# A change to a kernel

A Trainium2 kernel in raw Bass. Each change is traced through the code before it is run; then its result is given, and at the end why.

## The inputs

From the reference program:

~~~python
D_MODEL = 1024
BATCH = 1
SEQ = 256
DEPTH = 1
DEC_BATCH = 8
DEC_SEQ = 8
PAST_LEN = 1024
PAGE_SIZE = 128
HEAD_DIM = 64
NSA_HEADS = D_MODEL // 128
NSA_KV_GROUPS = 2
NSA_REP = NSA_HEADS // NSA_KV_GROUPS
CMP_BLOCK = 32
CMP_STRIDE = 16
CMP_HIDDEN = 2 * HEAD_DIM
SEL_BLOCK = 64
N_SEL = 16
WINDOW = 512
DIFF_HEADS = D_MODEL // 256
DIFF_DV = 2 * HEAD_DIM
ROT_DIM = HEAD_DIM // 4
ROPE_THETA = 500000.0
N_EXPERTS = 32
TOP_K = 4
D_FF = D_MODEL
SWIGLU_LIMIT = 7.0
SWIGLU_ALPHA = 1.702
RMS_EPS = 1e-5
Q_BLOCK = 128
SEL_Q_BLOCK = 32
EXPERT_BLOCK = 128
FORCE_BONUS = 1e4
SCALE = HEAD_DIM ** -0.5
Q_NSA_W = NSA_HEADS * HEAD_DIM
KV_NSA_W = 2 * NSA_KV_GROUPS * HEAD_DIM
GATE_NSA_W = 3 * NSA_HEADS
Q_DIFF_W = DIFF_HEADS * 2 * HEAD_DIM
V_DIFF_W = DIFF_HEADS * DIFF_DV
IN_COLS = Q_NSA_W + 3 * KV_NSA_W + GATE_NSA_W + 2 * Q_DIFF_W + V_DIFF_W + 2 * D_MODEL
kernel_name = 'nsa_diffattn_gated_moe_step'
~~~

The reference program's inputs, by name, type and shape:

~~~text
x_prompt: float32 [1, 256, 1024]
x_sample: float32 [8, 8, 1024]
cache_cmp_kv: float32 [1, 80, 128, 2, 2, 64]
cache_sel_kv: float32 [1, 80, 128, 2, 2, 64]
state_win_kv: float32 [1, 8, 512, 2, 2, 64]
cache_diff_k: float32 [1, 80, 128, 4, 2, 64]
cache_diff_v: float32 [1, 80, 128, 4, 128]
page_table: int32 [8, 8]
norm_mix: float32 [1, 1024]
w_in: float32 [1, 1024, 4888]
cmp_pe: float32 [1, 2, 32, 64]
w_cmp1: float32 [1, 2, 2048, 128]
w_cmp2: float32 [1, 2, 128, 64]
diff_lambda: float32 [1, 4, 64]
diff_subln: float32 [1, 128]
w_br_nsa: float32 [1, 512, 1024]
w_br_diff: float32 [1, 512, 1024]
w_out: float32 [1, 1024, 1024]
norm_ffn: float32 [1, 1024]
w_router: float32 [1, 1024, 32]
b_router: float32 [1, 32]
w_gate_up: float32 [1, 32, 1024, 2048]
b_gate_up: float32 [1, 32, 2048]
w_down: float32 [1, 32, 1024, 1024]
b_down: float32 [1, 32, 1024]
norm_final: float32 [1024]
~~~

## The kernel

This version passes the check below. Parts that the changes do not touch are left out, as marked.

~~~python
import numpy as np
import concourse.bass as bass
from concourse import mybir
from contextlib import ExitStack
F32 = mybir.dt.float32
BF16 = mybir.dt.bfloat16
I32 = mybir.dt.int32
U32 = mybir.dt.uint32
ALU = mybir.AluOpType
ACT = mybir.ActivationFunctionType
AX = mybir.AxisListType.X
SP, POOL = mybir.EngineType.SP, mybir.EngineType.Pool
D = 1024
KD = D // 128
SEQ = 256
NB, NT = 8, 8
NS = NB * NT
NTOK = SEQ + NS
ROWS = (128, 128, NS)
# ... lines 20 to 31 left out
NE, TOPK, DFF = 32, 4, 1024
# ... lines 33 to 39 left out
BS = 64
NBLK_OVER = 20
NBLK = NE + NBLK_OVER
# ... lines 43 to 94 left out
        at, where = 0, {}
# ... lines 96 to 100 left out
class Steps:
    def __init__(self, eng, own, primed=()):
        self.eng, self.default, self.base, self.last = eng, own, {}, None
        self.n = {s.name: 1 for s in primed}
    def __call__(self, ins, sem=None):
        sem = sem or self.default
        self.n[sem.name] = self.n.get(sem.name, 0) + 1
        ins.then_inc(sem, 1)
        self.last = (sem, self.n[sem.name])
    def own(self):
        sem, n = self.last
        self.eng.wait_ge(sem, self.base.get(sem.name, 0) + n)
    def enter(self, i, per, first=0):
# ... lines 114 to 121 left out
        self.base, self.last = {}, None
def build(nc, io, const_a, at_a, const_b, at_b):
    ctx = ExitStack()
    with ctx:
        sem = lambda name: ctx.enter_context(nc.semaphore(name))
        arena = ctx.enter_context(nc.sbuf_tensor("arena", [128, 53200], F32))
        PS = ctx.enter_context(nc.psum_tensor("PS", [128, 8 * 512], F32))
        def at(off, *dims):
            n = int(np.prod(dims))
            v = arena[:, off:off + n]
            if len(dims) == 2:
                return v.rearrange("p (a b) -> p a b", b=dims[1])
            if len(dims) == 3:
                return v.rearrange("p (a b c) -> p a b c", b=dims[1], c=dims[2])
            if len(dims) == 4:
                return v.rearrange("p (a b c d) -> p a b c d", b=dims[1], c=dims[2], d=dims[3])
            return v
        def bank(k, n=512, off=0):
            return PS[:, 512 * k + off:512 * k + off + n]
# ... lines 141 to 203 left out
        def load(eng, name, dst, src, **kw):
# ... lines 205 to 207 left out
            eng.dma_start(dst, src, **kw).then_inc(loaded[name][0], 16)
        def arrived(eng, name):
            eng.wait_ge(loaded[name][0], loaded[name][1])
# ... lines 211 to 259 left out
        def gates_stored(eng, n):
            eng.wait_ge(gate_stored[n % 2], sum(32 if gate_unit(m)[1] == 2 else 16 for m in range(n % 2, n + 1, 2)))
# ... lines 262 to 269 left out
        def out_done(eng, n, sems=tp_out):
            eng.wait_ge(sems[0], n // 2 + 1)
            if n >= 1:
                eng.wait_ge(sems[1], (n + 1) // 2)
# ... lines 274 to 313 left out
        def past(eng, s, n):
            eng.wait_ge(s, n + 1)
# ... lines 316 to 335 left out
        FIRST_KEYS = tuple(range(-NPAGE, 0))
# ... lines 337 to 342 left out
        def groups_out(e, i, n, final=False):
            first = sum(group_engine(m) == e for m in FIRST_KEYS)
# ... lines 345 to 348 left out
        def group_out(eng, i, name, final=False):
# ... lines 350 to 352 left out
        def l_out_done(eng, i, n, final=False):
# ... lines 354 to 363 left out
        def cmp_pages(eng, pages, i, b, these=range(NPAGE), first=False):
            cmp_d = io["cache_cmp_kv"][0].rearrange("n p c g d -> n p (c g d)")
            for pg in these:
                if pg % RUN == 0 and (b or not first):
                    eng.wait_ge(cmp_turned, i * 4 + (2 * b - 1 + pg // RUN) if not first else pg // RUN + 1)
                eng.dma_start(in_runs(cmp_raw, pg // RUN, pg % RUN),
                              cmp_d[bass.ds(pages[pg], 1)].rearrange("a (n r k) f -> (a r) n k f", r=4, k=RUN)).then_inc(cmp_in[pg // RUN], 16)
        def win_pages(eng, i):
            win_d = io["state_win_kv"][0].rearrange("n p c g d -> n p (c g d)")
            for b in range(2):
                eng.dma_start(win_raw[:, b], win_d[bass.ds(2 * i + b, 1)].rearrange("a (p r) n -> (a p) r n", r=RUN)).then_inc(win_in[b], 16)
# ... lines 375 to 409 left out
        def pool_attention(pool, st):
# ... lines 411 to 425 left out
            for n in range(12):
# ... lines 427 to 436 left out
                else:
                    for h in range(2):
                        pool.dma_start(gate_pre[0:NS, c0 + 256 * h:c0 + 256 * h + 256], gate_stage[n % 2][64 * h:64 * h + 64, 0:256]).then_inc(gate_stored[n % 2], 16)
# ... lines 440 to 649 left out
        def l_evac(eng, st, i, name, copy, final=False, n=None):
# ... lines 651 to 709 left out
        def act_attention(act, st):
# ... lines 711 to 715 left out
            def turn(i, final):
                def ev(*names):
                    for name in names:
                        if not (final and name[:2] == "nk"):
                            assert group_engine(group_at(name, final), final) == 0, name
                            l_evac(act, st, i, name, copy, final)
                def exp(k, turn_k, out, src, sums):
                    act.wait_ge(l_nmx, i * EXPS + turn_k)
                    st(nc.scalar.activation(out, src, ACT.Exp, bias=smx[:, k:k + 1], scale=SCALE, accum_out=sums), l_exp)
# ... lines 725 to 742 left out
                st(nc.scalar.activation(sqj, osq, ACT.Square, accum_out=lsum[:, 5:6]), l_sq)
# ... lines 744 to 763 left out
        def dve_attention(dve, st):
# ... lines 765 to 771 left out
            def turn(i, final):
                def ev(*names):
                    for name in names:
                        if not (final and name[:2] == "nk"):
                            assert group_engine(group_at(name, final), final) == 1, name
# ... lines 777 to 785 left out
                newd = const("newd", NB // 2, NS)[:, bass.ds(i, 1), :].rearrange("p a n -> p (a n)")
# ... lines 787 to 805 left out
                st(V.scalar_tensor_tensor(imp, imp, lcf[:, 5:6], const("blk"), ALU.is_equal, ALU.mult))
# ... lines 807 to 809 left out
                st(V.tensor_scalar(dropm, const("blk_of"), lcf[:, 6:7], NEG, ALU.is_equal, ALU.mult))
# ... lines 811 to 820 left out
                st(V.tensor_tensor(lhalf, const("half"), lcf[:, 3:4].to_broadcast([128, 2]), ALU.mult))
                past(dve, l_sc, i * SCORES + SC_NSA)
                st.own()
                newn = const("newn", NB // 2, NS)[:, bass.ds(i, 1), :].rearrange("p a n -> p (a n)")
# ... lines 825 to 828 left out
                st(V.tensor_tensor(old, old, drop.unsqueeze(2).to_broadcast([128, 16, 16, RUN]), ALU.add))
# ... lines 830 to 862 left out
                st(V.scalar_tensor_tensor(osm.rearrange("p (a d) -> p a d", a=2), pv_nsa[:, 2].unsqueeze(1).to_broadcast([128, 2, 64]), lcf[:, 0:1],
                                          onrm[:, 0:64].unsqueeze(1).to_broadcast([128, 2, 64]), ALU.mult, ALU.add), l_osm)
# ... lines 865 to 880 left out
        lgt = alloc(3)
        gsig = at(27136, 3, 2 * D)
        x5 = at(33280, 3, D)
        mT = at(36352, KD, NTOK)
        bias16 = at(24576, 1536).bitcast(BF16)
        CONST_B = 40448
# ... lines 887 to 899 stand in the diff
            nonlocal zo
            zo += int(np.prod(dims))
            assert zo <= 53200, zo
            return at(zo - int(np.prod(dims)), *dims)
# ... lines 904 to 911 stand in the diff
        etmp = at(zo - 24 * NE, NBLK_OVER, NE)
        dtmp_at = zo - 12 * NE
        pair_cmp = at(dtmp_at, 12, NBLK // 2 - 1)
        rank1, rk, nb = zalloc(3, NE), zalloc(128), zalloc(128)
        cc, ncol, nr, ovb = zalloc(1), zalloc(1), zalloc(NE), zalloc(NE + 1)
        qq, qa, qb_ = zalloc(3, NE), zalloc(3, NE), zalloc(3, NE)
        ebf, novp, dest = zalloc(NBLK), zalloc(1), zalloc(3, TOPK)
# ... lines 919 to 930 stand in the diff
        ones16, lower16, msk16 = (zalloc(n // 2).bitcast(BF16) for n in (128, 128, 3 * NE))
        def dispatch_const(name, *dims):
            off, n = at_b[name]
            return at(CONST_B + off, *(dims or (n,)))
        br_full, m_done, z_full, x2_done = (sem(n) for n in ("br_full", "m_done", "z_full", "x2_done"))
        m_tp, m_out = sem("m_tp"), [sem("m_out_act"), sem("m_out_dve")]
        sq_done, var5, root5, hn_ready = (sem(n) for n in ("sq_done", "var5", "root5", "hn_ready"))
        lg_full, gt_in, gt_exp, msk_ready, rk_full, nb_ready, ov_full = (
            sem(n) for n in ("lg_full", "gt_in", "gt_exp", "msk_ready", "rk_full", "nb_ready", "ov_full"))
        blocks_ready, hot_ready = sem("blocks_ready"), sem("hot_ready")
        gsig_ready = sem("gsig_ready")
        pool_clear, marks_ready = sem("pool_clear"), sem("marks_ready")
        bias_ready = sem("bias_ready")
# ... lines 944 to 950 stand in the diff
                             "a_tp", "a_out", "yb_full", "y_ready"))
        comb_full, comb_added, spread_ready = sem("comb_full"), sem("comb_added"), sem("spread_ready")
        sq8, var8, root8, out_ready, out_stored = (sem(n) for n in ("sq8", "var8", "root8", "out_ready", "out_stored"))
        dx, sum_ready = sem("dve_experts_own"), sem("sum_ready")
        primed += [x_tp, yb_full, a_out, a_ready, y_ready, spread_ready]
        comb = [PS[:, 512 * b:512 * b + 1024].rearrange("p (a n) -> p a n", n=512) for b in (6, 2)]
# ... lines 957 to 959 left out
        T_ORDER = (0, 2, 1)
# ... lines 961 to 971 left out
        def m_out_done(eng, n):
            eng.wait_ge(m_out[0], n // 2 + 1)
            if n >= 1:
                eng.wait_ge(m_out[1], (n + 1) // 2)
        wgu = io["w_gate_up"][0].rearrange("e (p k) n -> e p k n", k=KD)
        wdn = io["w_down"][0].rearrange("e (h p k) n -> e p h k n", h=2, k=4)
# ... lines 978 to 984 stand in the diff
            w_nsa = io["w_br_nsa"][0].rearrange("(g r d) n -> g d r n", g=2, r=4)
            w_dif = io["w_br_diff"][0].rearrange("(k p) n -> p k n", p=128)
            for c in range(2):
                sp.wait_ge(l_hid, 2 * PAIRS_OF_SEQ - 1 + c)
                for g in range(2):
                    load(sp, "br", br_n[64 * g:64 * g + 64, 2 * c:2 * c + 2], w_nsa[g, :, 2 * c:2 * c + 2])
                for k in (c, c + 2):
                    load(sp, "br", br_d[:, k], w_dif[:, k])
                if c == 0:
# ... lines 994 to 996 left out
                    load(sp, "gates0", gsig[0:ROWS[0], 0], gate_pre[0:ROWS[0], 0:2 * D])
            past(sp, l_sc, PAIRS_OF_SEQ * SCORES)
            for t in (1, 2):
                load(sp, f"gates{t}", gsig[0:ROWS[t], t], gate_pre[0:ROWS[t], 2 * D * t:2 * D * t + 2 * D])
# ... lines 1001 to 1004 left out
            load(sp, "late", gffn, io["norm_ffn"].rearrange("a (p k) -> p (a k)", k=KD))
            load(sp, "late", gffn_kp, io["norm_ffn"].rearrange("a (k p) -> p (a k)", p=128), allow_slow_non_contiguous=True)
            load(sp, "late", wr, io["w_router"][0].rearrange("(k p) e -> p k e", p=128))
            load(sp, "late", rb, io["b_router"].to_broadcast([128, NE]))
            load(sp, "late", nfin, io["norm_final"].rearrange("(a n) -> a n", a=1).to_broadcast([128, D]))
            for s in range(3):
                load(sp, "bias", b32[32 * s:32 * s + 32, 0:2 * D], io["b_gate_up"][0])
                load(sp, "bias", b32[32 * s:32 * s + 32, 2 * D:3 * D], io["b_down"][0])
            for t in range(3):
# ... lines 1014 to 1029 stand in the diff
                    sp.wait_ge(e_used, i * 12 + (c - 7))
                    gate_up_weights(sp, first, c)
                for h in range(2):
                    sp.wait_ge(e_used, i * 12 + (h - 9))
                    down_weights(sp, late, 1, h)
                for c in range(4):
                    sp.wait_ge(e_used, i * 12 + (c - 1))
                    gate_up_weights(sp, second, c)
                for h in range(2):
                    sp.wait_ge(e_used, i * 12 + (h - 3))
                    down_weights(sp, first, 0, h)
            for c in range(4):
                sp.wait_ge(e_used, 5 + c)
                gate_up_weights(sp, 2, c)
            for h in range(2):
                sp.wait_ge(e_used, 9 + h)
                down_weights(sp, 2, 0, h)
            for c in range(4):
                sp.wait_ge(e_used, 11 + c)
                gate_up_weights(sp, 3, c)
            def pair_weights_as_freed(i, first, second):
                for c in range(4):
                    sp.wait_ge(e_used, i * 12 + (c - 7))
                    gate_up_weights(sp, first, c)
                for h in range(2):
                    sp.wait_ge(e_used, i * 12 + (h - 3))
                    down_weights(sp, first, 0, h)
                for c in range(4):
                    sp.wait_ge(e_used, i * 12 + (c - 1))
                    gate_up_weights(sp, second, c)
            def second_down(i, second):
                for h in range(2):
                    sp.wait_ge(e_used, i * 12 + (h + 3))
# ... lines 1063 to 1077 left out
            for h, k0, k1, landed in ((0, 0, 2, down_in[1][0]), (0, 2, 4, end_in[0]), (1, 0, 2, down_in[1][1]), (1, 2, 3, end_in[1]), (1, 3, 4, end_in[2])):
                if k0 == 0:
                    sp.wait_ge(e_used, more * 12 + (6 * NE - 9 + h))
                sp.dma_start(down_w[1][h][:, k0:k1], expert_rows(wdn[last, :, h, k0:k1, :], last)).then_inc(landed, 16)
# ... lines 1082 to 1086 left out
        def pool_moe(pool, st):
# ... lines 1088 to 1090 left out
            def bias_rows(u, b):
                G.tensor_copy(bsel[u][0:96], b.to_broadcast([96, BS])).then_inc(bias_row[u], 1)
# ... lines 1093 to 1101 left out
        def pe_merge(pe):
            def tp(n, items):
                if n >= 2:
                    pe.wait_ge(m_out[n % 2], n // 2)
                for src, col in items:
                    r, c = src.shape[0], src.free_size()
                    last = nc.tensor.transpose(bank(n % 2)[0:c, col:col + r], src, ident[0:r, 0:r])
                last.then_inc(m_tp, 1)
# ... lines 1110 to 1118 left out
            def out_proj(v, ks=range(KD)):
                if 0 in ks:
                    m_out_done(pe, 2 * (v // 2) + 1)
                for k in ks:
                    for v2 in ((v,) if v < 4 else (4, 5)):
                        t, nh = V3[v2]
                        r, p = ROWS[t], 64 * (v2 - 4) if v2 > 4 else 0
                        last = nc.tensor.matmul(bank(Z_BANK[v])[p:p + r], mT[:, k, 128 * t:128 * t + r], w_out[:, k, 512 * nh:512 * nh + 512], start=(k == 0), stop=(k == KD - 1))
                if KD - 1 in ks:
                    last.then_inc(z_full, 1)
            def x2_t(t, half):
                j, r = T_ORDER.index(t), ROWS[t]
                pe.wait_ge(x2_done, 2 * j + (half + 1 if t == 1 else 2))
                tp(6 + 2 * j + half, [(x5[0:r, t, 128 * k:128 * k + 128], r * (k % 4)) for k in range(4 * half, 4 * half + 4)])
            def logits(t, half):
# ... lines 1134 to 1140 stand in the diff
            rank = lambda t: bank(3 if t % 2 else 2)[:, NE * t:NE * t + NE]
            def ranks(t, s):
                return nc.tensor.matmul(rank(t), (lower16 if s == t else ones16)[0:ROWS[s]], mask(s), start=(s == 0), stop=(s == t))
            def total(s):
                return nc.tensor.matmul(rank(3), ones16[0:ROWS[s]], mask(s), start=(s == 0), stop=(s == 1))
            def count(s):
                return nc.tensor.matmul(bank(3)[0:NE, 128:129], mask(s), ones16[0:ROWS[s], 0:1], start=(s == 0), stop=(s == 1))
            def first_pick(t, ks=range(KD)):
                pe.wait_ge(hn_ready, T_ORDER.index(t) + 1)
                pe.wait_ge(pick_ready, T_ORDER.index(t) + 1)
                for k in ks:
                    last = nc.tensor.matmul(bank(4 + k // 4)[:, 128 * (k % 4):128 * (k % 4) + 128], hn[t][0:ROWS[t], 128 * k:128 * k + 128], pick[0:ROWS[t], t],
# ... lines 1153 to 1188 left out
            out_proj(3, range(7, KD))
# ... lines 1190 to 1192 left out
            first_pick(0, range(4, KD))
# ... lines 1194 to 1196 left out
            for s in T_ORDER:
                ranks(1, s)
            for s in T_ORDER:
                total(s)
            for s in T_ORDER:
# ... lines 1202 to 1206 left out
                nc.tensor.matmul(bank(7)[:, 0:NE], nb[0:NE], dispatch_const("before")[0:NE], start=True, stop=True)
# ... lines 1208 to 1213 left out
            def picked(p):
                pe.wait_ge(pick_ready, p + 3)
                for t in range(3):
                    for h in range(2):
                        last = nc.tensor.matmul(bank(h), pick[0:ROWS[t], t], hn[t][0:ROWS[t], 512 * h:512 * h + 512], start=(t == 0), stop=(t == 2))
                last.then_inc(pick_full, 1)
            def rows_t(p):
                for k in range(KD):
                    if k % 4 == 0:
                        pe.wait_ge(hg_ready, p * 2 + (k // 4 - 1))
                    last = nc.tensor.transpose(bank(k // 4)[:, 128 * (k % 4):128 * (k % 4) + 128], hg[:, 128 * k:128 * k + 128], ident)
                last.then_inc(x_tp, 1)
            def slot_marks():
# ... lines 1227 to 1242 stand in the diff
                        between[k]()
                pe.wait_ge(bias_row[u], i + 1)
                for role in range(2):
                    for h in range(2):
                        last = nc.tensor.matmul(bank(2 + role + 2 * u)[64 * h:64 * h + 64], bsel[u][0:96, 0:BS],
                                                bias16[0:96, D * role + 512 * h:D * role + 512 * h + 512], start=False, stop=True)
# ... lines 1249 to 1254 left out
            def down(i, u, between=None, final=False):
                past(pe, a_out, i * 2 + (u + 1))
                for c in range(KD):
                    if c % 4 == 0:
                        pe.wait_ge(down_in[u][c // 4], i * 16 + (IN_BASE + 16))
                    if final and c in (2, 6, 7):
                        n = (2, 6, 7).index(c)
# ... lines 1262 to 1265 left out
                    if c % 4 == 3:
                        last.then_inc(e_used, 1)
                    if c == 3 and between:
                        between()
                for h in range(2):
                    last = nc.tensor.matmul(bank(6 + u)[64 * h:64 * h + 64], bsel[u][0:96, 0:BS], bias16[0:96, 2 * D + 512 * h:2 * D + 512 * h + 512],
# ... lines 1272 to 1321 left out
        def act_merge(act, st):
            A = nc.scalar.activation
            for v, (t, nh) in enumerate(V3):
# ... lines 1325 to 1327 left out
                st(A(gv, gv, ACT.Sigmoid), gsig_ready)
            nc.scalar.activation(ssf[:, 8:9], ident[:, 0:1], ACT.Sqrt)
            def evac(n, dst):
                r = dst.free_size() // 4
                act.wait_ge(m_tp, n + 1)
                st(A(dst, bank(0)[:, 0:4 * r].rearrange("p (k n) -> p k n", k=4), ACT.Copy), m_out[0])
# ... lines 1334 to 1347 stand in the diff
                square(t, x5[0:r, t, 512 * (t == 1):D], ssf[0:r, t:t + 1])
# ... lines 1349 to 1355 stand in the diff
            st(A(gt, gt, ACT.Exp), gt_exp)
            def picked_out(p):
                act.wait_ge(pick_full, p)
                past(act, x_tp, p)
                for h in range(2):
                    A(hg[:, 512 * h:512 * h + 512], bank(h), ACT.Copy).then_inc(hg_ready, 1)
            def sigmoid(i, u):
                act.wait_ge(g1_ready, i * 2 + (u + 1))
                A(sg1, g1, ACT.Sigmoid, scale=ALPHA).then_inc(sg_ready, 1)
            def acts_out(i, u):
                act.wait_ge(a_tp, i * 2 + (u + 1))
                if not isinstance(i, int):
                    past(act, yb_full, i * 2 + (u - 1))
                A(aT[u], bank(2 + 2 * u).rearrange("p (k n) -> p k n", k=4), ACT.Copy).then_inc(a_out, 1)
            def rows_y(i, u):
                past(act, yb_full, i * 2 + (u + 1))
                if u == 0 and not (isinstance(i, int) and i == 0):
                    act.wait_ge(comb_full, i * 3)
                A(ypair[64 * u:64 * u + 64, 0:512], bank(6 + u)[0:64], ACT.Copy)
                A(ypair[64 * u:64 * u + 64, 512:D], bank(6 + u)[64:128], ACT.Copy).then_inc(y_ready, 1)
            nc.scalar.activation(ssf[:, 8:9], ident[:, 0:1], ACT.Sigmoid)
            sigmoid(0, 0)
            act.wait_ge(m_tp, 13)
            st(A(slot_tg.rearrange("p q c -> p (q c)"), bank(7)[:, 0:NBLK], ACT.Copy), m_out[0])
# ... lines 1380 to 1401 left out
            nc.scalar.activation(ssf[:, 8:9], ident[:, 0:1], ACT.Sqrt)
            past(act, yb_full, end * 2 + 2)
            A(ypair[64:128, 0:512], bank(7)[0:64], ACT.Copy).then_inc(y_ready, 1)
            def square(k):
                act.wait_ge(sum_ready, k + 1)
                if k < 2:
                    t = LAST_TILES[k]
                    r = ROWS[t]
                    st(A(sqf[t][0:r], x5[0:r, t], ACT.Square, accum_out=ssf[0:r, t:t + 1]), sq8)
                else:
                    n0 = slice(512 * (k - 2), 512 * (k - 1))
                    st(A(sqf[1][:, n0], x5[:, 1, n0], ACT.Square, accum_out=ssf[:, 6:7] if k == 2 else ssf[:, 1:2]), sq8)
            def root(t):
                r = ROWS[t]
                act.wait_ge(var8, LAST_TILES.index(t) + 1)
                st(A(ssf[0:r, 3 + t:4 + t], ssf[0:r, 3 + t:4 + t], ACT.Sqrt), root8)
# ... lines 1418 to 1424 left out
        def dve_merge(dve, st):
            V = nc.vector
            def merge(v):
# ... lines 1428 to 1432 left out
                gd = gsig[0:r, t, D + 512 * nh:D + 512 * nh + 512]
# ... lines 1434 to 1437 left out
            def evac(n, dst):
                r = dst.free_size() // 4
                dve.wait_ge(m_tp, n + 1)
                st(V.tensor_copy(dst, bank(1)[:, 0:4 * r].rearrange("p (k n) -> p k n", k=4)), m_out[1])
            def merged_out(t):
                evac(2 * t + 1, mT[:, 4:8, 128 * t:128 * t + ROWS[t]])
# ... lines 1444 to 1465 left out
            st(V.tensor_tensor(wr, wr, gffn_kp.unsqueeze(2).to_broadcast([128, KD, NE]), ALU.mult))
            dve.wait_ge(pool_clear, 1)
            arrived(dve, "disp")
            st(V.memset(lg, 0.0))
# ... lines 1470 to 1473 left out
            st(V.tensor_scalar(ohb[0:96, 0:NE], dispatch_const("expert")[0:96], dispatch_const("pmod")[0:96], None, ALU.is_equal), hot_ready)
            st(V.memset(ohb[0:96, NBLK:NBLK + 2], 0.0))
            def residual(v):
                t, nh = V3[v]
                dve.wait_ge(z_full, Z_ORDER.index(min(v, 4)) + 1)
# ... lines 1479 to 1481 left out
            def rstd(t):
                s = ssf[0:ROWS[t], 3 + t:4 + t]
                if t == 1:
                    dve.wait_ge(sq_done, 3)
                    op(V.tensor_scalar, ssf[:, 6:7], ssf[:, 6:7], 1.0 / D, EPS, ALU.mult, ALU.add)
                    dve.wait_ge(sq_done, 4)
                    st(V.scalar_tensor_tensor(s, ssf[:, 1:2], 1.0 / D, ssf[:, 6:7], ALU.mult, ALU.add), var5)
                else:
                    dve.wait_ge(sq_done, T_ORDER.index(t) + 1)
                    st(V.tensor_scalar(s, ssf[0:ROWS[t], t:t + 1], 1.0 / D, EPS, ALU.mult, ALU.add), var5)
# ... lines 1492 to 1498 stand in the diff
                for t in tiles:
                    r = ROWS[t]
                    st(V.scalar_tensor_tensor(lg[0:r, t], bank(6)[0:r, NE * t:NE * t + NE], ssf[0:r, 3 + t:4 + t], rb[0:r], ALU.mult, ALU.add))
                for t in tiles:
                    st.own()
                    st(V.max(v8[:, t], lg[:, t]))
                for t in tiles:
                    st.own()
                    st(V.max_index(i8u[:, t], v8[:, t], lg[:, t]))
# ... lines 1508 to 1510 left out
                op(V.tensor_tensor, oh[:, ts], dispatch_const("expert").unsqueeze(1).unsqueeze(1).to_broadcast([128, n, TOPK, NE]),
                   i8f[:, ts].unsqueeze(3).to_broadcast([128, n, TOPK, NE]), ALU.is_equal)
                st(V.reduce_max(msk16.rearrange("p (t e) -> p t e", e=NE)[:, ts], oh[:, ts].rearrange("p t k e -> p t e k"), AX), msk_ready)
            slot1 = dispatch_const("token")[:, 1:BS + 1]
# ... lines 1515 to 1517 left out
            def first_rows(t, p):
                st(V.tensor_tensor(pick[:, t].rearrange("p (e s) -> p e s", e=2), slot1.unsqueeze(1).to_broadcast([128, 2, BS]),
                                   rank1[:, t, 2 * p:2 * p + 2].unsqueeze(2).to_broadcast([128, 2, BS]), ALU.is_equal), pick_ready if p == 0 or t == 2 else None)
# ... lines 1521 to 1542 left out
            st(V.tensor_tensor(gt, v8[:, :, 0:TOPK], v8[:, :, 0:1].to_broadcast([128, 3, TOPK]), ALU.subtract), gt_in)
# ... lines 1544 to 1547 left out
            def steps_over(out, src, ge):
                cmp = ALU.is_ge if ge else ALU.is_gt
                op(V.tensor_scalar, out, src, float(BS), None, cmp)
                for c in range(2, NTOK // BS if NTOK % BS == 0 else NTOK // BS + 1):
                    op(V.scalar_tensor_tensor, out, src, float(BS * c), out, cmp, ALU.add)
            steps_over(ncol[0:NE], cc[0:NE], False)
            st(V.tensor_copy(nb[0:NE], ncol[0:NE].to_broadcast([NE, 128])), nb_ready)
            def rows_out(st, u, b=0):
                x = PS[:, 512 * b:512 * b + 1024].rearrange("p (k n) -> p k n", k=KD)[:, :, BS * u:BS * u + BS]
                st(V.tensor_tensor(hTm[:, :, BS * u:BS * u + BS], x, gffn.unsqueeze(2).to_broadcast([128, KD, BS]), ALU.mult), x_out)
# ... lines 1558 to 1565 left out
            op(V.tensor_tensor, gt, gt, gts.unsqueeze(2).to_broadcast([128, 3, TOPK]), ALU.mult)
# ... lines 1567 to 1571 left out
            ovb3 = ovb[:, 0:NE].unsqueeze(1).to_broadcast([128, 3, NE])
            ex3 = dispatch_const("expert").unsqueeze(1).to_broadcast([128, 3, NE])
# ... lines 1574 to 1578 left out
            op(V.scalar_tensor_tensor, qb_, qq, -float(BS), rk3, ALU.mult, ALU.add)
            op(V.scalar_tensor_tensor, qa, qa, float(BS), qb_, ALU.mult, ALU.add)
            for t in range(3):
                op(V.tensor_tensor, dtmp[:, t], oh[:, t], qa[:, t].unsqueeze(1).to_broadcast([128, TOPK, NE]), ALU.mult)
            op(V.reduce_sum, dest.rearrange("p t k -> p (t k)"), dt12, AX)
            iota, dflat = dispatch_const("token")[:, 0:2 * BS], dest.rearrange("p t k -> p (t k)")
            def pick_rows(st, dm):
                for k in range(TOPK):
                    for t in range(3):
                        d = dm[:, TOPK * t + k:TOPK * t + k + 1]
                        st(V.scalar_tensor_tensor(pick[:, t], iota, d, pick[:, t], ALU.is_equal, ALU.add) if k else
                           V.tensor_scalar(pick[:, t], iota, d, None, ALU.is_equal), pick_ready if (k, t) == (TOPK - 1, 2) else None)
                    if k < TOPK - 1:
                        st.own()
            st(V.tensor_scalar(from_pair, dflat, float(2 * BS), None, ALU.subtract))
            pf, sf = pairn.unsqueeze(2), slotn.unsqueeze(2)
            op(V.tensor_tensor, pair_cmp, dflat.unsqueeze(2).to_broadcast([128, 12, NBLK // 2 - 1]),
# ... lines 1596 to 1602 stand in the diff
                st(V.tensor_scalar(pair_tg[:, TOPK * t:TOPK * t + TOPK, :, 0], at_pair[:, TOPK * t:TOPK * t + TOPK], dispatch_const("tokid")[:, t:t + 1], None, ALU.mult),
                   marks_ready if t == 2 else None)
            def next_pick(st, p):
                st(V.tensor_scalar(from_pair, from_pair, float(2 * BS), None, ALU.subtract))
                dve.wait_ge(pick_full, p - 1)
                st.own()
                pick_rows(st, from_pair)
            op(V.tensor_tensor, nr, nr, ovb[:, 0:NE], ALU.add)
            op(V.tensor_tensor, etmp, nr.unsqueeze(1).to_broadcast([128, NBLK_OVER, NE]), dispatch_const("over").unsqueeze(2).to_broadcast([128, NBLK_OVER, NE]), ALU.is_le)
            op(V.reduce_sum, ebf[:, NE:NBLK], etmp, AX)
            op(V.tensor_scalar, ebf[:, NE:NBLK], ebf[:, NE:NBLK], float(NE - 1), None, ALU.min)
            st(V.tensor_copy(ebi, ebf))
            op(V.tensor_scalar, ohb[0:96, NE:NBLK], ebf[0:96, NE:NBLK], dispatch_const("pmod")[0:96], None, ALU.is_equal)
# ... lines 1616 to 1621 left out
            def swiglu(i, u):
# ... lines 1623 to 1629 left out
                elif not isinstance(i, int):
# ... lines 1631 to 1633 left out
            def spread_gates(st, i):
                st(V.tensor_copy(cur_tg, slot_tg[:, bass.ds(i, 1), :].rearrange("p a c -> p (a c)")))
                st.own()
                st(V.tensor_scalar(spread, dispatch_const("token"), cur_tg[:, 0:1], cur_tg[:, 1:2], ALU.is_equal, ALU.mult), spread_ready)
# ... lines 1638 to 1640 left out
            def add_rows(t, c):
# ... lines 1642 to 1644 left out
                return [V.tensor_tensor(x5[0:NS, 2, 512 * h:512 * h + 512], x5[0:NS, 2, 512 * h:512 * h + 512], bank(c)[64 * h:64 * h + 64], ALU.add) for h in range(2)]
# ... lines 1646 to 1652 left out
            with dve.Fori(1, more + (NE // 2 - 1)) as i:
# ... lines 1654 to 1666 left out
                for h in range(2):
                    v = x5[0:NS, 2, 512 * h:512 * h + 512]
# ... lines 1669 to 1681 left out
            V.tensor_copy(ypair[64:128, 512:D], bank(7)[64:128]).then_inc(y_ready, 1)
            def variance(t):
                r = ROWS[t]
                sv = ssf[0:r, 3 + t:4 + t]
                if t == 1:
                    dve.wait_ge(sq8, 4)
                    st(V.scalar_tensor_tensor(sv, ssf[:, 1:2], 1.0 / D, ssf[:, 6:7], ALU.mult, ALU.add), var8)
                else:
                    dve.wait_ge(sq8, LAST_TILES.index(t) + 1)
                    st(V.tensor_scalar(sv, ssf[0:r, t:t + 1], 1.0 / D, EPS, ALU.mult, ALU.add), var8)
            def last_rstd(t):
                sv = ssf[0:ROWS[t], 3 + t:4 + t]
                dve.wait_ge(root8, LAST_TILES.index(t) + 1)
                st(V.reciprocal(sv, sv))
            def final_norm(t):
# ... lines 1697 to 1699 left out
                st(V.scalar_tensor_tensor(x5[0:r, t], x5[0:r, t], ssf[0:r, 3 + t:4 + t], nfin[0:r], ALU.mult, ALU.mult), out_ready)
# ... lines 1701 to 1715 left out
            st(V.tensor_scalar(ssf[:, 6:7], ssf[:, 6:7], 1.0 / D, EPS, ALU.mult, ALU.add))
# ... lines 1717 to 1721 left out
        def _(sp):
# ... lines 1723 to 1740 left out
            load(sp, "small", dl, io["diff_lambda"].rearrange("a m d -> a (m d)").to_broadcast([128, 256]))
# ... lines 1742 to 1757 left out
            sp.dma_start(gate_dram, gates[0:NS, 2, :]).then_inc(gate_rows, 16)
# ... lines 1759 to 1803 left out
        def _(pe):
# ... lines 1805 to 1902 left out
            def values(s):
# ... lines 1904 to 1912 left out
                else:
                    if t and kind == "sel":
                        pe.wait_ge(nsa_out, 1)
                    n, rows = stage_groups(s) // 2, min(128, unit_keys(2 * s))
# ... lines 1917 to 1933 left out
            for s in range(n + 1):
# ... lines 1935 to 1938 left out
                for g in GATE_FIRST[s]:
                    if s - 2 in DIF:
                        pe.wait_ge(dif_out, DIF.index(s - 2) + 1)
# ... lines 1942 to 1959 left out
        def projection_out(eng, st, q, which, copy):
            for s in range(2):
                j = PAIRS[q][s]
                eng.wait_ge(pj_full, 5 * (q % 3) + 2 * s + which + 1)
                place(copy, st, j, which, bank(proj_bank(q, 2 * s + which)), 128, which)
            eng.wait_ge(pj_full, 5 * (q % 3) + 5)
# ... lines 1966 to 2007 left out
        def prompt_evac(eng, st, s, which, copy):
            if s >= 1:
                eng.wait_ge(pv_full, s)
            rows = min(128, unit_keys(2 * s))
            for j in range(stage_groups(s)):
                n = G_STAGE[s] + j
                if n % 2 == which:
                    eng.wait_ge(tp_full, n + 1)
# ... lines 2016 to 2022 left out
        def _(act):
# ... lines 2024 to 2065 left out
            for n in range(15):
# ... lines 2067 to 2072 left out
                if n == QK_HID + 4:
                    act.wait_ge(ph_full, 2)
                    act.wait_ge(pool_own, 9)
                    for c in range(2):
                        rows = slice(64 * c, 64 * c + PWIN)
# ... lines 2078 to 2093 left out
            def exps(u):
# ... lines 2095 to 2098 left out
                for m in range(4):
                    st(nc.scalar.activation(x[:, m], p[:, m], ACT.Exp, bias=nmx[:, u % 2, m:m + 1], scale=SCALE,
                                            accum_out=sm[:, u % 4, m:m + 1]), e_ready if m == 3 else None)
# ... lines 2102 to 2291 left out
def kernel(**inputs):
# ... lines 2293 to 2297 left out
    const_a, at_a, const_b, at_b = shape_constants()
    arrays, io = {}, {}
    for name in _INS:
        a = _np.ascontiguousarray(inputs[name])
        arrays["in_" + name] = a
        io[name] = nc.dram_tensor("in_" + name, a.shape, _mybir.dt.from_np(a.dtype), kind="ExternalInput").ap()
    for name, a in (("const_a", const_a), ("const_b", const_b)):
        arrays["in_" + name] = a
        io[name] = nc.dram_tensor("in_" + name, a.shape, _mybir.dt.from_np(a.dtype), kind="ExternalInput").ap()
    for name, shape in _OUTS:
        io[name] = nc.dram_tensor("out_" + name, shape, F32, kind="ExternalOutput").ap()
# ... lines 2309 to 2311 left out
~~~

## The check

Each version is built for the chip and then run in the instruction-level simulator with its race detector on. The run must end, and the outputs must be finite and agree with the reference within bounds. A version can fail by a data race, a semaphore race, a deadlock, NaN or inf, wrong values, a read of memory that it has not written, or a refusal by the build. The simulator fills memory that was never written with NaN and refuses most reads of bytes that still belong to an earlier tile.

## Change 1, to the kernel above

~~~diff
--- before.py
+++ after.py
@@ -887,13 +887,13 @@
         cstb = at(CONST_B, const_b.shape[1])
         br_n, br_d = at(10240, 4, D), at(14336, 4, D)
         w_out = at(0, KD, D)
-        hn, x2T = [at(o2, D) for o2 in (32256, 46536, 47560)], at(27648, KD, NTOK)
+        hn, x2T = [at(o2, D) for o2 in (32256, 46536, 47560)], [at(26112, KD, 128), at(39424, KD, 128), at(38912, KD, NS)]
         hg, hTm = at(31232, D), at(26112, KD, 2 * BS)
         g1, sg1, u1, av = (at(27136 + 512 * k, 512) for k in range(4))
         aT = [at(29184 + 512 * u, 4, 128) for u in range(2)]
         ypair = at(30208, D)
         sqf = [at(D * t, D) for t in range(3)]
-        gu_w = at(8192, KD, 2 * D)
+        gu_w, gu_first = at(8192, KD, 2 * D), at(27136, 2, 2 * D)
         down_w = [[at(o2, 4, D) for o2 in places] for places in ((0, 4096), (36352, 42440))]
         zo = 42440
         def zalloc(*dims):
@@ -904,8 +904,10 @@
         b32, r32 = zalloc(3 * D), zalloc(3 * D)
         mid16 = b32[:, 0:1536].bitcast(BF16)
         nfin = zalloc(D)
-        wr, rb, gffn, gffn_kp = zalloc(KD, NE), zalloc(NE), zalloc(KD), zalloc(KD)
-        lg, v8, i8 = zalloc(3, NE), zalloc(3, 8), zalloc(3, 8)
+        gffn, gffn_kp = zalloc(KD), zalloc(KD)
+        at_pair = at(zo, 12, NBLK // 2)
+        wr, rb, lg = zalloc(KD, NE), zalloc(NE), zalloc(3, NE)
+        v8, i8 = zalloc(3, 8), zalloc(3, 8)
         i8u = i8.bitcast(U32)
         i8f, gt, gts = zalloc(3, TOPK), zalloc(3, TOPK), zalloc(3)
         oh, dtmp = zalloc(3, TOPK, NE), zalloc(3, TOPK, NE)
@@ -919,12 +921,13 @@
         ebi, novi = zalloc(NBLK).bitcast(I32), zalloc(1).bitcast(I32)
         ohb = zalloc(NBLK // 2 + 1).bitcast(BF16)
         bsel = [zalloc(BS // 2).bitcast(BF16) for _ in range(2)]
-        ssf, sq5 = zalloc(9), at(30208, D)
+        ssf, sq5 = zalloc(9), at(31232, D)
         pad = zalloc(4)
         pairn, slotn = zalloc(3 * TOPK), zalloc(3 * TOPK)
         slot_tg, cur_tg = zalloc(NBLK // 2, 2), zalloc(2)
         spread = zalloc(NTOK)
-        at_slot, at_pair = at(29184, 12, 2 * BS), at(30720, 12, NBLK // 2)
+        at_slot = [at(31232, 8, 2 * BS), at(CONST_B + const_b.shape[1], 4, 2 * BS)]
+        assert CONST_B + const_b.shape[1] + 8 * BS <= 41800
         zero16 = at(dtmp_at, 256).bitcast(BF16)[0:32]
         pair_tg = zalloc(12 * NBLK).rearrange("p (a q c) -> p a q c", a=12, c=2)
         pick, from_pair = at(41800, 3, 2 * BS), zalloc(12)
@@ -944,7 +947,7 @@
         pick_ready, pick_full, hg_ready = sem("pick_ready"), sem("pick_full"), sem("hg_ready")
         gu_in, down_in, IN_BASE = place_in[0:4], (sel_in[0:2], sel_in[2:4]), 64 * PAIRS_OF_SEQ
         end_in, END_BASE = (*win_in, dk_in[0]), (16 * PAIRS_OF_SEQ, 16 * PAIRS_OF_SEQ, 128 * PAIRS_OF_SEQ)
-        e_used = sem("e_used")
+        e_used, second_in = sem("e_used"), sem("second_in")
         bias_row = [sem(f"bias_row{u}") for u in range(2)]
         x_tp, x_out, gu_full, g1_ready, sg_ready, a_ready, a_tp, a_out, yb_full, y_ready = (
             sem(n) for n in ("x_tp", "x_out", "gu_full", "g1_ready", "sg_ready", "a_ready",
@@ -978,7 +981,7 @@
         def expert_rows(src, e):
             return src if isinstance(e, int) else src.rearrange("a p k n -> (a p) k n")
         def gate_up_weights(eng, e, c):
-            eng.dma_start(gu_w[:, 2 * c:2 * c + 2, :], expert_rows(wgu[e, :, 2 * c:2 * c + 2, :], e)).then_inc(gu_in[c], 16)
+            eng.dma_start(gu_w[:, (2 * c + 6) % KD:(2 * c + 6) % KD + 2, :], expert_rows(wgu[e, :, 2 * c:2 * c + 2, :], e)).then_inc(gu_in[c], 16)
         def down_weights(eng, e, u, h):
             eng.dma_start(down_w[u][h], expert_rows(wdn[e, :, h, :, :], e)).then_inc(down_in[u][h], 16)
         def sync_merge(sp):
@@ -1014,16 +1017,20 @@
                 load(sp, "late", x5[0:ROWS[t], t, :], x_rows[t])
             sp.wait_ge(br_full, 5)
             load(sp, "disp", cstb, io["const_b"])
-            for c in range(4):
-                gate_up_weights(sp, 0, c)
+            for c in range(3):
+                sp.dma_start(gu_w[:, 2 * c:2 * c + 2, :], wgu[0, :, 2 * c:2 * c + 2, :]).then_inc(gu_in[c], 16)
+            sp.wait_ge(m_tp, 4)
+            sp.dma_start(gu_first, wgu[0, :, 6:8, :]).then_inc(gu_in[3], 16)
+            sp.dma_start(gu_w[:, 6:8, :], wgu[1, :, 0:2, :]).then_inc(second_in, 16)
             sp.wait_ge(bias_ready, 1)
             down_weights(sp, 1, 1, 1)
             sp.wait_ge(z_full, 5)
             for h in range(2):
                 down_weights(sp, 0, 0, h)
+            sp.wait_ge(lg_full, 3)
             down_weights(sp, 1, 1, 0)
-            for c in range(4):
-                sp.wait_ge(e_used, c + 1)
+            for c in range(1, 4):
+                sp.wait_ge(e_used, c)
                 gate_up_weights(sp, 1, c)
             def pair_weights(i, first, late, second):
                 for c in range(4):
@@ -1134,7 +1141,7 @@
                 j, r = T_ORDER.index(t), ROWS[t]
                 pe.wait_ge(m_out[half], 4 + j)
                 for k in range(4 * half, 4 * half + 4):
-                    last = nc.tensor.matmul(bank(6)[0:r, NE * t:NE * t + NE], x2T[:, k, 128 * t:128 * t + r], wr[:, k, :], start=(k == 0), stop=(k == KD - 1))
+                    last = nc.tensor.matmul(bank(6)[0:r, NE * t:NE * t + NE], x2T[t][:, k], wr[:, k, :], start=(k == 0), stop=(k == KD - 1))
                 if half:
                     last.then_inc(lg_full, 1)
             mask = lambda t: msk16[0:ROWS[t], NE * t:NE * t + NE]
@@ -1227,16 +1234,20 @@
                 pe.wait_ge(marks_ready, 1)
                 for a in range(12):
                     r = ROWS[a // TOPK]
-                    last = nc.tensor.matmul(bank(7)[:, 0:NBLK], at_slot[0:r, a], pair_tg[0:r, a].rearrange("p q c -> p (q c)"), start=(a == 0), stop=(a == 11))
+                    last = nc.tensor.matmul(bank(7)[:, 0:NBLK], at_slot[a // 8][0:r, a % 8], pair_tg[0:r, a].rearrange("p q c -> p (q c)"), start=(a == 0), stop=(a == 11))
                 last.then_inc(m_tp, 1)
             def gate_up(i, u, between={}):
+                first = isinstance(i, int) and i == 0
                 for k in range(KD):
-                    if k % 2 == 0:
+                    if k == 0 and not (first and u == 0):
+                        pe.wait_ge(*((second_in, 16) if first else (gu_in[0], i * 32 + 16 * u)))
+                    elif k % 2 == 0:
                         pe.wait_ge(gu_in[k // 2], i * 32 + 16 * (u + 1))
+                    rows = gu_w[:, (k + 6) % KD] if u or not first else gu_w[:, k] if k < 6 else gu_first[:, k - 6]
                     for role in range(2):
                         for h in range(2):
                             last = nc.tensor.matmul(bank(2 + role + 2 * u)[64 * h:64 * h + 64], hTm[:, k, BS * u:BS * u + BS],
-                                                    gu_w[:, k, D * role + 512 * h:D * role + 512 * h + 512], start=(k == 0), stop=False)
+                                                    rows[:, D * role + 512 * h:D * role + 512 * h + 512], start=(k == 0), stop=False)
                     if k % 2:
                         last.then_inc(e_used, 1)
                     if k in between:
@@ -1334,14 +1345,14 @@
             for t in range(3):
                 evac(2 * t, mT[:, 0:4, 128 * t:128 * t + ROWS[t]])
             def square(t, x, to):
-                st(A(at(30208, x.free_size())[0:ROWS[t]], x, ACT.Square, accum_out=to), sq_done)
+                st(A(sq5[0:ROWS[t], 0:x.free_size()], x, ACT.Square, accum_out=to), sq_done)
             for j, t in enumerate(T_ORDER):
                 r = ROWS[t]
                 if t == 1:
                     act.wait_ge(x2_done, 5)
                     st.own()
                     square(t, x5[0:r, t, 0:512], ssf[0:r, 6:7])
-                    evac(6 + 2 * j, x2T[:, 0:4, 128 * t:128 * t + r])
+                    evac(6 + 2 * j, x2T[t][:, 0:4])
                 act.wait_ge(x2_done, 2 * j + 2)
                 if j:
                     st.own()
@@ -1349,7 +1360,7 @@
                 act.wait_ge(var5, 2 * j + 1)
                 st(A(ssf[0:r, 3 + t:4 + t], ssf[0:r, 3 + t:4 + t], ACT.Sqrt), root5)
                 if t != 1:
-                    evac(6 + 2 * j, x2T[:, 0:4, 128 * t:128 * t + r])
+                    evac(6 + 2 * j, x2T[t][:, 0:4])
                 act.wait_ge(var5, 2 * j + 2)
                 st(A(hn[t][0:r].rearrange("p (k q) -> p k q", k=KD), x5[0:r, t].rearrange("p (q k) -> p k q", k=KD), ACT.Copy, scale=ssf[0:r, 3 + t:4 + t]), hn_ready)
             act.wait_ge(gt_in, 1)
@@ -1492,7 +1503,7 @@
                 dve.wait_ge(root5, T_ORDER.index(t) + 1)
                 st(V.reciprocal(s, s), var5)
             def x2_out(t):
-                evac(7 + 2 * T_ORDER.index(t), x2T[:, 4:8, 128 * t:128 * t + ROWS[t]])
+                evac(7 + 2 * T_ORDER.index(t), x2T[t][:, 4:8])
             def chosen(tiles):
                 dve.wait_ge(lg_full, len(tiles) if 0 in tiles else 3)
                 st.own()
@@ -1596,7 +1607,9 @@
                dispatch_const("pair128").unsqueeze(1).to_broadcast([128, 12, NBLK // 2 - 1]), ALU.is_ge)
             op(V.reduce_sum, pairn, pair_cmp, AX)
             op(V.scalar_tensor_tensor, slotn, pairn, -float(2 * BS), dflat, ALU.mult, ALU.add)
-            st(V.tensor_tensor(at_slot, iota.unsqueeze(1).to_broadcast([128, 12, 2 * BS]), sf.to_broadcast([128, 12, 2 * BS]), ALU.is_equal))
+            for a0, marks in zip((0, 8), at_slot):
+                n = marks.shape[1]
+                st(V.tensor_tensor(marks, iota.unsqueeze(1).to_broadcast([128, n, 2 * BS]), sf[:, a0:a0 + n].to_broadcast([128, n, 2 * BS]), ALU.is_equal))
             op(V.tensor_tensor, at_pair, dispatch_const("pair").unsqueeze(1).to_broadcast([128, 12, NBLK // 2]), pf.to_broadcast([128, 12, NBLK // 2]), ALU.is_equal)
             st(V.tensor_tensor(pair_tg[:, :, :, 1], at_pair, gt.rearrange("p t k -> p (t k)").unsqueeze(2).to_broadcast([128, 12, NBLK // 2]), ALU.mult))
             for t in range(3):
~~~

### Trace

1. Hunks in order.
 - `x2T` becomes three buffers, at 26112, 39424 and 38912. `gu_first` is added at 27136, 4096 words.
 - `gffn` and `gffn_kp` are allocated earlier. `at_pair` aliases the words of `wr`, `rb` and `lg`.
 - `sq5` moves to 31232. `at_slot` becomes two buffers with an assert.
 - Semaphore `second_in` is added.
 - `gate_up_weights` puts chunk c at row (2c+6)%8.
 - The opening weight loads in SP are rewritten, with waits `m_tp, 4` and `lg_full, 3` added, and `e_used, c` in place of `c + 1`.
 - `logits`, `slot_marks`, `gate_up`, `square`, both evacuations and the marks writes follow the new names.

2. `x2T` places. `x2T[0]` is 26112..27136, exactly `hTm`. Could `rows_out` overwrite it before `logits(0)` reads it? DVE passes `dve.wait_ge(lg_full, ...)` up to 3 in `chosen`, and computes ranks and `nb` before the place where `rows_out` is even defined. `x2T[2]` is 38912..39424 and `x2T[1]` is 39424..40448, between the end of `mT` (36352+2560=38912) and `CONST_B`. `down_w[1][0]` covers 36352..40448, and its first load now follows `sp.wait_ge(lg_full, 3)`. The three logits increments cover every read. Shapes: `x2T[t][:, k]` is [128, 128] or [128, 64], and the `evac` destination has r = 4*r/4 columns. These agree.

3. `gu_first`, 27136..31232, covers gsig tiles 0 and 1 (27136..29184 and 29184..31232). `m_tp` at 4 means transposes 0 to 3, both halves of tiles 0 and 1, by `evac(2 * t, ...)` and `evac(2 * t + 1, ...)`. The merges that fed them were finished before. Later users are `g1`, `sg1`, `u1`, `av`, `aT` and `ypair`. `swiglu`'s waits are left out, but its values come from the banks that `gate_up(0, 0)` must fill first. The former users `sq5`, `x2T`, `at_slot` and `at_pair` have all moved off these words.

4. `sq5` at 31232..32256 is the low half of gsig tile 2. Could ACT square tile 0 before transposes 4 and 5 read there? ACT itself waits `m_tp` 5 through `evac(4)`. Transpose 5 is covered if DVE's `merged_out(2)` precedes `residual`. `residual` is defined after the merging section, but the calls are left out, so this stays unproved and no finding rests on it.

5. `at_slot`. The first part is 31232..32256, the same words as `hg` and `sq5`. DVE has passed `sq_done` 4. ACT writes `hg` only in `picked_out`, and after its definition the printed ACT order is `sigmoid(0, 0)`, then `act.wait_ge(m_tp, 13)`. Twelve transposes plus `slot_marks` make 13, so PE has read the marks. The second part is 512 words, and the assert keeps it at or below `pick` at 41800. The width of `const_b` is left out. Indices: a=0..7 use part 0, a=8..11 use part 1 at 0..3. The `op` that follows waits for the step count of the last step, which includes both marks writes, before `marks_ready` is raised.

6. `at_pair` is 12*26=312 words: `wr` 256, `rb` 32 and 24 words of `lg`. PE's last `wr` read precedes `lg_full` 3, and `rb` and `lg` are read in `chosen` on DVE itself. `gffn`, still needed by `rows_out`, lies below the alias. The total of `zalloc` is unchanged.

7. Row mapping in `gate_up`. Expert 0 reads `gu_w[:, k]` for k=0..5 and `gu_first[:, 0]` and `[:, 1]` for k=6,7. Expert 1 reads (k+6)%8: 6,7,0,1,2,3,4,5. Its chunk 0 was loaded to `gu_w[:, 6:8]`; chunks 1, 2, 3 go to rows 0, 2, 4. Is each freed? Chunk c overwrites expert 0's chunk c-1, whose reads end with `e_used` = c. The new wait `sp.wait_ge(e_used, c)` is exactly that. For expert 2, `sp.wait_ge(e_used, 5 + c)` frees the rows of expert 1's chunk c, with the same mapping on both sides. No bytes are overwritten early.

8. Counts. Expert 1's chunk 0 is counted in `second_in`, so expert e≥2 finds 16e in `gu_in[0]`: the wait is i*32+16u = 16e. The other three waits are 16(e+1). For i=0, u=0, k=0 the `elif` waits for `gu_in[0]` 16. All totals are right, so there is no deadlock on a missing increment.

9. Can an increment of another DMA meet one of those waits? Take `gu_in[1]`. Expert 0's chunk 1 adds 16. PE at k=2 of `gate_up(0, 0)` does `pe.wait_ge(gu_in[1], 16)`. The next DMA on that semaphore is `gate_up_weights(sp, 1, 1)`, after `sp.wait_ge(e_used, 1)`. `e_used` 1 comes from the last matmul of k=1, before PE reaches its wait at k=2. So SP may issue the second DMA with the first still in flight and PE's wait for 16 not yet passed.

10. Is there another line that proves the first DMA landed? SP's waits between the two are `m_tp`, `bias_ready`, `z_full`, `lg_full` and `e_used` 1. None follows a wait on `gu_in[1]`, since PE's first one is at k=2. Being on one SP queue does not order the two DMAs' increments of one semaphore. The Trainium skill's DMA page says completion is not FIFO per issuing engine, and that two DMAs in flight sharing one semaphore let early engine completions of the later fill the count of the earlier.

11. The same holds for c=2 (`e_used` 2 comes from k=3, PE's wait on `gu_in[2]` is at k=4) and for c=3 (`e_used` 3 comes from k=5, the wait on `gu_in[3]` is at k=6, where expert 0's DMA fills `gu_first`). The old loop waited `e_used, c + 1`, which comes after PE's wait and reads of chunk c; the removed count carried that ordering. Chunk 0 received `second_in`, but chunks 1 to 3 did not. From expert 2 on, the wait is again for the same chunk of the preceding expert, so the fault is confined to this first handover.

12. `lg_full` on SP: could it block a load that the logits need? `wr`, `x5` and the constants are issued before it, and the logits need no expert weights. No cycle appears in the printed lines.

13. Weighing: the address moves hold where visible, and step 4 has an unseen remainder. The one ordering the printed lines lose is on `gu_in[1..3]`, where a wait for 16 can be met by increments of two DMAs. In simulated time the first chunks probably landed long before, so values would likely be right, and only a detector working from ordering would object. The forecast is a semaphore race at the handover from expert 0 to expert 1. The main doubt is whether the detector orders DMAs of one queue.

Verdict before the run: it fails with a semaphore race (chance of passing: 27 in 100).

### Result

The version failed with a semaphore race.

~~~text
SemaphoreRace: SP (I-706) increments semaphore 144:place_in1 from 16 to 32 and is not ordered after PE (I-3951)'s wait for it >= 16, which can be met by SP (I-693) (incremented it to 16) and also by this update: on hardware the wait may pass after either.
~~~

## Trying a fix

Steps 9 to 11 found it: SP (I-693) is expert 0's chunk 1, SP (I-706) expert 1's, and PE (I-3951) the wait for `place_in1`, alias `gu_in[1]`, >= 16. Every handover c = 1 to 3 needs the first load's 16 counted before the second is issued.

~~~diff
--- before.py
+++ after.py
@@ -1032,4 +1032,5 @@
             for c in range(1, 4):
                 sp.wait_ge(e_used, c)
+                sp.wait_ge(gu_in[c], 16)
                 gate_up_weights(sp, 1, c)
             def pair_weights(i, first, late, second):
~~~

SP now sees `gu_in[c]` at 16 before it issues the increment to 32, so that increment follows the one PE counts, for all three chunks. The awaited loads were issued earlier and depend on nothing later in SP, so no cycle arises; `e_used, c` and all totals stay. The remaining risk is a fault hidden behind this one, chiefly the new place of `sq5` against transpose 5, which rests on calls left out. Chance of passing: 85 in 100.

The patched version passed the check.

The run confirms that the semaphore race is gone and that no second fault shows in the simulator; it was not run on a chip. The patch cures the fault at all three handovers and keeps the early reuse. It gives up having both loads of a chunk in flight. "Every handover c = 1 to 3 needs the first load's 16 counted" is too strong: order after PE's wait would also do.

## Why change 1 failed

The wait `e_used, c` frees the overwritten rows but says nothing of the semaphore. Before the change, `e_used, c + 1` put the second load of each chunk behind PE's own wait on `gu_in[c]`.

The rule is in the message and in the Trainium skill's page on DMA: with two DMAs in flight on one semaphore, the later one's early engine completions fill the count. On a chip PE could multiply by weights that have not landed (not run).

The trace in hindsight. The forecast before the change's run was right. Steps 9 and 10 decided it and hold. The result settles step 13's doubt "whether the detector orders DMAs of one queue" only for the increments of these two DMAs on one semaphore: there it did not take queue order as protection. Recounted: 16e for `gu_in[0]`, 312 words for `at_pair`, 1024 and 512 for the marks, 13 for `m_tp`. Step 4 rested on left-out lines and was marked so; the width of `const_b` in step 5 is also unseen, with only the assert to bound it. The patched version passed with both places unchanged.

To carry over. When a change lets a DMA reuse a buffer earlier by lowering the count it waits for, check that its increment still follows either the consumer's wait on that semaphore or the increments which that wait counts, and not only the last read of the overwritten bytes.
